# A change to a kernel

A Trainium2 kernel in Tile for eight cores. Each change is traced through the code before it is run; then its result is given, and at the end why.

## The inputs

From the reference program:

~~~python
D_MODEL = 1024
BATCH = 1
SEQ = 2048
DEPTH = 1
GRID_W = 64
CTX_LEN = 256
HG_DK = 128
HG_HEADS = (D_MODEL // 2) // HG_DK
HG_DV = (D_MODEL // 2) // HG_HEADS
HG_WIDTH = HG_HEADS * HG_DV
RET_HEADS = 4
RET_DK = (D_MODEL // 2) // RET_HEADS
RET_DV = RET_DK
RET_WIDTH = RET_HEADS * RET_DV
MIX_WIDTH = HG_WIDTH + RET_WIDTH
CHUNK = 64
D_FF = ((8 * D_MODEL // 3 + 127) // 128) * 128
CONV_W = 3
ROPE_THETA = 10000.0
EPS = 1e-6
IN_SIZES = (HG_HEADS * HG_DK, HG_WIDTH, HG_HEADS * HG_DK, HG_HEADS * HG_DK, HG_WIDTH,
            RET_HEADS * RET_DK, RET_HEADS * RET_DK, RET_WIDTH, RET_WIDTH)
IN_WIDTH = sum(IN_SIZES)
IN_OFFSETS = tuple(sum(IN_SIZES[:i + 1]) for i in range(len(IN_SIZES) - 1))
kernel_name = 'hymba_hgrn2_retention_convffn_dit_block'
_drawn_inputs = setup_float32
def setup_float32(seed: int = 0) -> dict:
    key = jax.random.key(0)
    ks = jax.random.split(key, 19)
    f32 = jnp.float32
    def nrm(k, shape, s):
        return jax.random.normal(k, shape, f32) * s
    x = nrm(ks[0], (BATCH, SEQ, D_MODEL), 1.0)
    c = nrm(ks[1], (BATCH, D_MODEL), 1.0)
    ctx = nrm(ks[2], (BATCH, CTX_LEN, D_MODEL), 1.0)
    c_ctx = nrm(ks[3], (D_MODEL,), 1.0)
    w_mod = nrm(ks[4], (DEPTH, D_MODEL, 6 * D_MODEL), 0.5 * D_MODEL ** -0.5)
    b_mod = nrm(ks[5], (DEPTH, 6 * D_MODEL), 0.02)
    norm1_g = 1.0 + nrm(ks[6], (DEPTH, D_MODEL), 0.02)
    w_in = nrm(ks[7], (DEPTH, D_MODEL, IN_WIDTH), D_MODEL ** -0.5)
    hgrn_lb = nrm(ks[8], (2, DEPTH + 1, HG_HEADS * HG_DK), 0.1)
    hgrn_norm_g = 1.0 + nrm(ks[9], (DEPTH, HG_WIDTH), 0.02)
    base = jnp.log(2.0 ** (5.0 + jnp.arange(RET_HEADS, dtype=f32)) - 1.0)
    ret_decay = base + nrm(ks[10], (DEPTH, 2, RET_HEADS), 0.01)
    ret_norm_g = 1.0 + nrm(ks[11], (DEPTH, RET_WIDTH), 0.02)
    w_out = nrm(ks[12], (DEPTH, MIX_WIDTH, D_MODEL), MIX_WIDTH ** -0.5)
    norm2_g = 1.0 + nrm(ks[13], (DEPTH, D_MODEL), 0.02)
    w_up = nrm(ks[14], (DEPTH, D_MODEL, 2 * D_FF), D_MODEL ** -0.5)
    conv_w = nrm(ks[15], (DEPTH, CONV_W, D_FF), CONV_W ** -0.5)
    conv_b = nrm(ks[16], (DEPTH, D_FF), 0.01)
    w_down = nrm(ks[17], (DEPTH, D_FF, D_MODEL), D_FF ** -0.5)
    final_g = 1.0 + nrm(ks[18], (D_MODEL,), 0.02)
    return {'x': x, 'c': c, 'ctx': ctx, 'c_ctx': c_ctx, 'w_mod': w_mod, 'b_mod': b_mod,
            'norm1_g': norm1_g, 'w_in': w_in, 'hgrn_lb': hgrn_lb, 'hgrn_norm_g': hgrn_norm_g,
            'ret_decay': ret_decay, 'ret_norm_g': ret_norm_g, 'w_out': w_out, 'norm2_g': norm2_g,
            'w_up': w_up, 'conv_w': conv_w, 'conv_b': conv_b, 'w_down': w_down, 'final_g': final_g}
def setup_float32(seed=0):
    import zlib
    import numpy as np
    out = dict(_drawn_inputs(seed))
    spreads = {}
    factors = {'ctx': 3.39,
     'c_ctx': 3.307,
     'norm1_g': 5.401,
     'hgrn_lb': 3.385,
     'hgrn_norm_g': 8.0,
     'ret_norm_g': 8.0,
     'norm2_g': 8.0,
     'conv_b': 8.0,
     'final_g': 2.899}
    for name, (base, spread) in spreads.items():
        noise = np.random.default_rng([zlib.crc32(name.encode()), seed]).standard_normal(out[name].shape)
        drawn = base * np.exp(spread * noise) if base else spread * noise
        out[name] = __import__('jax').numpy.asarray(drawn.astype(out[name].dtype))
    for name, factor in factors.items():
        out[name] = (out[name] * factor).astype(out[name].dtype)
    return out
def setup_inputs():
    return {k: jnp.asarray(v).astype(jnp.bfloat16) for k, v in setup_float32(0).items()}
~~~

## The kernel

This version passes the check below. Parts that the changes do not touch are left out, as marked.

~~~python
import math
import numpy as np
import ml_dtypes
import concourse.bass as bass
from concourse import mybir
F32 = mybir.dt.float32
BF = mybir.dt.bfloat16
U8 = mybir.dt.uint8
ACTF = mybir.ActivationFunctionType
ALU = mybir.AluOpType
GROUPS = [list(range(8))]
D = 1024
# ... lines 13 to 37 left out
def _consts(nc):
# ... lines 39 to 44 left out
    cb = np.concatenate([np.eye(n), np.ones((n, n)), trf, trb, tgt_f, tgt_b], 1).astype(ml_dtypes.bfloat16)
# ... lines 46 to 53 left out
    cf = np.concatenate([relf, relb, mf, mb, tqf, tqb, posc], 1).astype(np.float32)
    sl = p[:, None] % 32
    tl = np.arange(32)[None, :]
    um = np.concatenate([(sl <= tl), (sl >= tl)], 1).astype(np.uint8)
    sel = np.zeros((16, 16 + 6 * 128), np.float32)
# ... lines 59 to 61 left out
    for i in range(2):
        sel[i, 16 + (4 + i) * 128 : 16 + (5 + i) * 128] = 1.0
# ... lines 64 to 69 left out
    rope = np.stack([np.cos(ang), np.sin(ang), -np.sin(ang)], 1).astype(np.float32)
    rope = rope.reshape(8, 2, 128, 192).transpose(0, 2, 1, 3).reshape(8, 128, 384)
    halo = np.zeros((8, 16, 2), np.float32)
    for c in range(8):
        if c > 0:
            halo[c, 8 + c - 1, 0] = 1.0
        if c < 7:
            halo[c, c + 1, 1] = 1.0
# ... lines 78 to 80 left out
    return dict(
        idn=nc.inline_tensor(np.ascontiguousarray(cb[:, :128]), name="c_idn"),
        cb=nc.inline_tensor(np.ascontiguousarray(cb[:, 128:]), name="c_cb"),
        cf=nc.inline_tensor(np.ascontiguousarray(cf), name="c_cf"),
        um=nc.inline_tensor(np.ascontiguousarray(um), name="c_um"),
        sel=nc.inline_tensor(sel, name="c_sel"),
        rope=nc.inline_tensor(np.concatenate([rope, hind], 2).reshape(1024, 386), name="c_rope"),
        halo=nc.inline_tensor(halo.reshape(128, 2).astype(ml_dtypes.bfloat16), name="c_halo"),
    )
def kernel(tc, ins, outs):
    nc = tc.nc
    V, S, T, P, Y = nc.vector, nc.scalar, nc.tensor, nc.gpsimd, nc.sync
    E = mybir.EngineType
    out = outs[0]
    pid = nc.partition_id()
    cons = _consts(nc)
    act = S.activation
    bc = lambda a, shape: a.broadcast_to(shape)
    with (
        tc.sbuf_pool(name="keep", bufs=1) as kp,
        tc.sbuf_pool(name="slabs", bufs=7) as slabs,
        tc.manual_schedule(engines={E.PE, E.Activation, E.Pool, E.SP}),
    ):
        mix = tc.sbuf_pool(name="mix", bufs=1)
        psA = tc.psum_pool(name="psA", bufs=1)
        mp = mix.__enter__()
        pp = psA.__enter__()
        early = tc.sbuf_pool(name="early", bufs=1)
# ... lines 109 to 114 stand in the diff
        ident = kp.tile([128, 128], BF, name="ident")[:]
        Y.dma_start(ident, cons["idn"][:, :])
        wmv = ins["w_mod"][0].rearrange("(k p) n -> p k n", p=128)
        wm = []
        for i in range(4):
            t_ = ep.tile([128, 2, 768], BF, name=f"wm{i}")
            Y.dma_start(t_[:], wmv[:, 2 * i : 2 * i + 2, :])
            wm += [t_[:, 0, :], t_[:, 1, :]]
        rd = mp.tile([128, 8], BF, name="rd")
        P.dma_start(rd[:], ins["ret_decay"].rearrange("l a b -> (l a b)").partition_broadcast(128))
        lbr = ep.tile([2, 2, 512], BF, name="lbr")
        P.dma_start(lbr[:], ins["hgrn_lb"][:, :, :])
# ... lines 127 to 133 stand in the diff
        P.dma_start(prm[8:16, :], ins["norm2_g"].rearrange("l (k p) -> (l k) p", p=128))
        P.dma_start(prm[16:20, :], ins["hgrn_norm_g"].rearrange("l (k p) -> (l k) p", p=128))
# ... lines 136 to 185 stand in the diff
        hind = rope[:, 384:386]
        rp = rope[:, 0:384].rearrange("p (b c f) -> p b c f", b=2, c=3)
        epsb = kp.tile([128, 1], F32, name="epsb")
        V.memset(epsb[:], EPS)
        zer = mp.tile([128, 128], BF, name="zer")
        V.memset(zer[:], 0.0)
        g1b = kp.tile([128, D], BF, name="g1b")
        g2b = kp.tile([128, D], BF, name="g2b")
        prmT = kp.tile([128, 112], F32, name="prmT")
        g05 = kp.tile([128, 8], F32, name="g05")
# ... lines 196 to 206 stand in the diff
        cx = ep.tile([128, 16], F32, name="cx")
        act(cth[:], pst[:], ACTF.Tanh, scale=0.5)
        V.tensor_copy(cx[:], pst[:])
        scT = ep.tile([128, 8, 2], BF, name="scT")
        V.scalar_tensor_tensor(
            out=scT[:].rearrange("p k w -> p w k"), in0=cth[:].rearrange("p (w k) -> p w k", w=2), scalar=1.0,
            in1=cx[:].rearrange("p (w k) -> p w k", w=2), op0=ALU.add, op1=ALU.mult)
        lth = ep.tile([2, 512], F32, name="lth")
        V.tensor_tensor(lth[:], lbr[:, 1, :], lbr[:, 0, :], op=ALU.subtract)
        act(lth[:], lth[:], ACTF.Tanh, scale=0.5)
        V.tensor_scalar(lth[:], lth[:], 1.0, -0.25, op0=ALU.add, op1=ALU.mult)
        lg = mp.tile([128, 8], F32, name="lg")
        V.tensor_scalar(lg[:], rd[:], -80.0, None, op0=ALU.max)
        act(lg[:], lg[:], ACTF.Exp, scale=-1.0)
        act(lg[:], lg[:], ACTF.Ln, bias=1.0)
        V.tensor_scalar(lg[:], lg[:], -1.0, None, op0=ALU.mult)
        psm = [bank(F32, (2, 512)), bank(F32, (2, 256))]
        for k in range(8):
            T.matmul(psm[0][:], lhsT=scT[:, k, :], rhs=wm[k][:, 0:512], start=k == 0, stop=k == 7)
            T.matmul(psm[1][:], lhsT=scT[:, k, :], rhs=wm[k][:, 512:768], start=k == 0, stop=k == 7)
# ... lines 227 to 237 stand in the diff
            V.tensor_scalar(rw[:, i, :], lg[:, d * 4 : d * 4 + 4], posc[:, c : c + 1], None, op0=ALU.mult)
        rD2 = mp.tile([128, 8], F32, name="rD2")
        act(rD2[:], lg[:], ACTF.Exp, scale=256.0)
        act(rw[:], rw[:], ACTF.Exp)
        gq = mp.tile([128, 2, 4, 256], BF, name="gq")
        em = ep.tile([128, 2, 4, 128], F32, name="em")
# ... lines 244 to 257 stand in the diff
        P.tensor_tensor(rmask[:], em[:, 0], em[:, 1], op=ALU.add)
        nh1 = mp.tile([128, 2, 512], F32, name="nh1", tag="nh")
        for d in range(2):
            ps = bank()
            T.matmul(ps[:], lhsT=sel[0:2, 16 + (4 + d) * 128 : 16 + (5 + d) * 128], rhs=lth[:], start=True, stop=True)
            V.tensor_copy(nh1[:, d, :], ps[:])
        psp = bank(BF, (128, 112))
        T.transpose(psp[:], prm[:], ident[0:112, 0:112])
        V.tensor_copy(prmT[:], psp[:])
# ... lines 267 to 274 stand in the diff
            V.tensor_scalar(cn[:, b, :], ctxb[:, b, :], rs1[:, 2 + b : 3 + b], None, op0=ALU.mult)
        xps = {}
        for nm, src in (("x", xn), ("c", cn)):
            for b in range(2):
                ps = pp.tile([128, 8, 128], BF, name="o_" + nm + str(b), tag="o" + str((nm == "c") * 2 + b), bufs=1)
                for k in range(8):
                    T.transpose(ps[:, k, :], src[:, b, k * 128 : k * 128 + 128], ident)
                xps[nm, b] = ps
        psT = bank(F32, (128, 6, 16))
        for i in range(6):
            T.matmul(psT[:, i, :], lhsT=modall[:, i * 128 : i * 128 + 128], rhs=sel[:, 0:16], start=True, stop=True)
        V.tensor_copy(modT[:].rearrange("p (r i) w -> p i r w", i=6), psT[:].rearrange("p i (r w) -> p i r w", w=2))
        A1 = mp.tile([128, 8, 2], F32, name="A1")
        V.scalar_tensor_tensor(out=A1[:], in0=modT[:, 8:16, :], scalar=1.0, in1=bc(prmT[:, 0:8].unsqueeze(2), (128, 8, 2)), op0=ALU.add, op1=ALU.mult)
        V.scalar_tensor_tensor(out=A2[:], in0=modT[:, 32:40, 0], scalar=1.0, in1=prmT[:, 8:16], op0=ALU.add, op1=ALU.mult)
# ... lines 290 to 308 stand in the diff
        wk_cm = tc.sbuf_pool(name="wk", bufs=3, reuse_waits="tile")
        wk = wk_cm.__enter__()
        def wf():
            return wk.tile([128, 512], F32, name="wf", tag="wf", bufs=4)
        def wb():
            return wk.tile([128, 512], BF, name="wb", tag="wb", bufs=5)
        h4 = lambda t: t[:].rearrange("p (h c) -> p h c", h=4)
# ... lines 316 to 322 stand in the diff
        voff = hoff + (pid & 1) * 64
        CO = {"ff": (0, 128, hoff), "fb": (128, 128, hoff), "rk": (256, 128, hoff), "hi": (384, 64, voff), "rv": (448, 64, voff)}
        psC = [pp.tile([128, 512], F32, name=f"psC{b}", tag=f"o{b}", bufs=1) for b in range(2)]
        def proj_ctx(f):
# ... lines 327 to 333 stand in the diff
        nhc = mp.tile([128, 2, 128], F32, name="nhc")
        rwc = mp.tile([128, 4], F32, name="rwc")
        V.tensor_copy(nhc[:], nh1[:, :, bass.ds(hoff, 128)])
        V.tensor_copy(rwc[:], rw[:, 2:6, bass.ds(ph, 1)].rearrange("p a b -> p (a b)"))
        for d in range(2):
            for b in range(2):
                ps = proj_tok(dirs[d], b)
                th = wf()
                act(th[:], ps[:], ACTF.Tanh, scale=0.5)
# ... lines 343 to 346 left out
                P.tensor_copy(km[d, b][:], kf[:])
        proj_ctx("ff")
        proj_ctx("fb")
        ckfs, ckm, clf = {}, {}, {}
        for b in range(2):
            ct = wf()[:, 0:256]
            act(ct, psC[b][:, 0:256], ACTF.Tanh, scale=0.5)
# ... lines 354 to 356 left out
            P.tensor_copy(ckm[b][:], ckfs[b])
        for d in range(2):
            for b in range(2):
                lf[d, b] = mp.tile([128, 512], BF, name=f"lf{d}{b}")
                act(lf[d, b][:], kfs[d, b][:], ACTF.Ln, scale=-1.0, bias=1.0)
        for b in range(2):
            clf[b] = mp.tile([128, 256], BF, name=f"clf{b}")
            act(clf[b][:], ckfs[b], ACTF.Ln, scale=-1.0, bias=1.0)
        vh, vr, rk = {}, {}, {}
        for b in range(2):
            ps = proj_tok("hi", b)
            vh[b] = mp.tile([128, 512], BF, name=f"vh{b}")
            V.tensor_copy(vh[b][:], ps[:])
        proj_ctx("hi")
        def rope_tok(ps, b, dst):
            pv = ps[:].rearrange("p (h g s f) -> p h g s f", h=4, g=2, s=2)
            cs = [rp[:, b, i, :].rearrange("p (g f) -> p g f", g=2).unsqueeze(1).broadcast_to((128, 4, 2, 32)) for i in range(3)]
# ... lines 374 to 376 left out
            for s_ in range(2):
                V.tensor_tensor(t1[:, :, :, s_, :], pv[:, :, :, s_, :], cs[0], op=ALU.mult)
# ... lines 379 to 381 left out
        for b in range(2):
            ps = proj_tok("rk", b)
            rk[b] = mp.tile([128, 512], BF, name=f"rk{b}")
# ... lines 385 to 395 left out
        snd = mp.tile([128, 8, 264], BF, name="snd", tag="snd")
# ... lines 397 to 404 left out
        def local_state(ty, d, b, n, kk, v, dec):
            psL = bank()
            for h in range(4):
                hs = slice(h * 128, h * 128 + 128)
                T.matmul(psL[:, hs], lhsT=kk[:, hs], rhs=v[:, hs], start=True, stop=True)
            if n == 0:
                Lnear[ty, d] = mp.tile([128, 512], BF, name=f"ln{ty}{d}")
                act(Lnear[ty, d][:], psL[:], ACTF.Copy)
            else:
                o = (128 if ty == "r" else 0) + d * 64
                for h in range(4):
                    hs = slice(h * 128, h * 128 + 128)
                    V.scalar_tensor_tensor(
                        out=snd[:, 2 * h : 2 * h + 2, o : o + 64],
                        in0=Lnear[ty, d][:, hs].rearrange("p (a v) -> p a v", a=2), scalar=dec[:, h : h + 1],
                        in1=psL[:, hs].rearrange("p (a v) -> p a v", a=2), op0=ALU.mult, op1=ALU.add)
# ... lines 421 to 423 left out
        ps_rv = [proj_tok("rv", 0)]
# ... lines 425 to 428 left out
        ps_rv.append(proj_tok("rv", 1))
        for b in range(2):
            vr[b] = mp.tile([128, 512], BF, name=f"vr{b}")
            act(vr[b][:], ps_rv[b][:], ACTF.Copy)
        khr = {}
        for (d, b) in ORD:
            khr[d, b] = lp.tile([128, 512], BF, name=f"khr{d}{b}", tag=f"khr{d}{b}")
            P.tensor_tensor(h4(khr[d, b]), h4(rk[b]), bc(rw[:, d, :].unsqueeze(2), (128, 4, 128)), op=ALU.mult)
        proj_ctx("rv")
# ... lines 438 to 442 left out
        local_state("r", 1, 0, 1, khr[1, 0], vr[0], rw[:, 7, :])
        Dcol = mp.tile([128, 4, 2, 4], F32, name="Dcol")
        for d in range(2):
            V.tensor_tensor(Dcol[:, :, :, d], bc(Dt[:, d, 0, :].unsqueeze(2), (128, 4, 2)), bc(Dt[:, d, 1, :].unsqueeze(2), (128, 4, 2)), op=ALU.mult)
            V.tensor_copy(Dcol[:, :, :, 2 + d], bc(rD2[:, d * 4 : d * 4 + 4].unsqueeze(2), (128, 4, 2)))
# ... lines 448 to 458 stand in the diff
            V.tensor_copy(cv[b][:], psC[b][:, 384:512])
            crk[b] = mp.tile([128, 2, 128], BF, name=f"crk{b}")
            for d in range(2):
                V.tensor_scalar(crk[b][:, d, :], psC[b][:, 256:384], rwc[:, d * 2 + b : d * 2 + b + 1], None, op0=ALU.mult)
            ps = bank(F32, (128, 256))
            for d in range(2):
                ds_ = slice(d * 128, d * 128 + 128)
                cross = (d == 0 and b == 0) or (d == 1 and b == 1)
                T.matmul(ps[:, ds_], lhsT=tgt[d], rhs=clf[b][:, ds_], start=True, stop=not cross)
                if cross:
                    T.matmul(ps[:, ds_], lhsT=ones_b, rhs=clf[1 - b][:, ds_], start=False, stop=True)
            ce = wb()[:, 0:256]
# ... lines 471 to 476 stand in the diff
        for b in range(2):
            ps = proj_tok("rq", b)
            rqs[b] = wb()
            rope_tok(ps, b, rqs[b][:])
        def proj_ch(f, hp):
            ps = bank(F32, (128, 2, 256))
# ... lines 483 to 489 stand in the diff
            for b in range(2):
                T.matmul(psS[:, d, :], lhsT=cke[b][:, d * 128 : d * 128 + 128], rhs=cv[b][:, 0:64], start=b == 0, stop=b == 1)
        for d in range(2):
            for b in range(2):
                T.matmul(psS[:, 2 + d, :], lhsT=crk[b][:, d, :], rhs=cv[b][:, 64:128], start=b == 0, stop=b == 1)
        Sch = mp.tile([128, 8, 4, 64], F32, name="Sch", tag="sch")
        for ty in range(4):
            V.tensor_copy(Sch[:, 0 if ty % 2 == 0 else 7, ty, :], psS[:, ty, :])
        hqT = lp.tile([128, 4, 256], BF, name="hqT", tag="kf01")
        for hp in range(2):
            ps = proj_ch("hq", hp)
            act(hqT[:, hp * 2 : hp * 2 + 2, :], ps[:], ACTF.Copy)
        Dr = mp.tile([128, 8, 4], F32, name="Dr")
        V.tensor_tensor(Dr[:], rcv[:, :, 256:260], rcv[:, :, 260:264], op=ALU.add)
        for i in range(7):
# ... lines 505 to 519 stand in the diff
        rqd = gq
        a16 = [lp.tile([128, 4, 128], BF, name=f"at{b}", tag=f"khr{b}{b}") for b in range(2)]
        dg = [lp.tile([128, 2, 4, 32], F32, name=f"dg{b}", tag=f"khr{b}{1 - b}") for b in range(2)]
        for b in range(2):
# ... lines 524 to 527 left out
        def k_trans(d, b):
            pt = bank(BF, (128, 4, 128))
            for h in range(4):
                T.transpose(pt[:, h, :], km[d, b][:, h * 128 : h * 128 + 128], ident)
            t_ = wb()
            act(t_[:], pt[:].rearrange("p h t -> p (h t)"), ACTF.Copy)
            kT[d, b] = h4(t_)
        variants = {}
        def attn_var(d, b, h):
            ps = bank()
            T.matmul(ps[:], lhsT=lf[d, b][:, h * 128 : h * 128 + 128], rhs=tri[d], start=True, stop=True)
            ex = wk.tile([128, 5, 128], BF, name="ex")
            act(ex[:, 0:4, :].rearrange("p v t -> p (v t)"), ps[:], ACTF.Exp)
            act(ex[:, 4, :], ps[:, 128:256], ACTF.Exp, scale=-1.0)
            V.tensor_scalar(ex[:, 1:5:3, :], ex[:, 1:5:3, :], 1e30, None, op0=ALU.min)
            q4 = qall[:, d, b, h]
            V.tensor_tensor(q4, ex[:, 0:4, :], bc(hqT[:, h, b * 128 : b * 128 + 128].unsqueeze(1), (128, 4, 128)), op=ALU.mult)
            k3 = wk.tile([128, 3, 128], BF, name="k3")
            V.tensor_tensor(k3[:], ex[:, 2:5, :], bc(kT[d, b][:, h, :].unsqueeze(1), (128, 3, 128)), op=ALU.mult)
# ... lines 547 to 549 left out
        def attn_mm(d, b, h):
            q4, k3 = variants[d, b, h]
            for j in range(4):
                js = slice(32 * j, 32 * j + 32)
                T.matmul(psDG[js, b, d, h, :], lhsT=k3[:, 2, js], rhs=q4[:, 1, js], start=True, stop=True, skip_group_check=True)
# ... lines 555 to 558 left out
            for (j, kv_, t0, t1, qv_) in offs:
                js = slice(32 * j, 32 * j + 32)
                T.matmul(psAT[b][js, h, t0:t1], lhsT=k3[:, kv_, js], rhs=q4[:, qv_, t0:t1], start=False, stop=True, skip_group_check=True)
        def attn_close(b):
            act(a16[b][:], psAT[b][:], ACTF.Copy)
# ... lines 564 to 612 left out
        for d in range(2):
            fs, ls = slice(128 - d * 128, 256 - d * 128), slice(d * 128, d * 128 + 128)
            V.tensor_tensor(rql[:, d], rqT[:, :, fs], gq[:, d, :, ls], op=ALU.mult)
            V.tensor_tensor(rqd[:, d], rqT[:], gq[:, d], op=ALU.mult)
        for c in range(8):
            w_ = wo[c // 4][:, c % 4, :]
            P.tensor_tensor(w_, w_, g1b[:], op=ALU.mult)
        ras = {}
        for b in range(2):
            bs = slice(b * 128, b * 128 + 128)
            ps = bank(F32, (128, 4, 128))
            for h in range(4):
                T.matmul(ps[:, h, :], lhsT=rkT[:, h, bs], rhs=rqT[:, h, bs], start=True, stop=True)
            ras[b] = wb()
            V.tensor_tensor(h4(ras[b]), ps[:], rmask[:], op=ALU.mult)
        oT = {}
        for ty in ("h", "r"):
            for hp in range(2):
                tg_ = {("h", 0): "o0", ("h", 1): "o1", ("r", 0): "o2", ("r", 1): "o3"}[ty, hp]
                oT[ty, hp] = pp.tile([128, 2, 256], F32, name=f"oT{ty}{hp}", tag=tg_, bufs=1)
        for ty in ("h", "r"):
            v = vh if ty == "h" else vr
            for hp in range(2):
                for hh in range(2):
                    h = hp * 2 + hh
                    hs = slice(h * 128, h * 128 + 128)
                    for b in range(2):
                        bs = slice(b * 128, b * 128 + 128)
                        at = a16[b][:, h, :] if ty == "h" else h4(ras[b])[:, h, :]
                        T.matmul(oT[ty, hp][:, hh, bs], lhsT=v[b][:, hs], rhs=at, start=hh == 0 and b == 0, stop=False, skip_group_check=True)
                    for d in range(2):
                        bs = slice(128 - d * 128, 256 - d * 128)
                        ql = qall[:, d, 1 - d, h, 0, :] if ty == "h" else rql[:, d, h, :]
                        T.matmul(oT[ty, hp][:, hh, bs], lhsT=Lnear[ty, d][:, hs], rhs=ql, start=False, stop=False, skip_group_check=True)
        sv = sin[:].rearrange("p (h a) (t v) -> p h a t v", a=2, t=4)
        Sn = {}
        Sall = mp.tile([128, 4, 8, 128], BF, name="Sall", tag="sch")
        for ti, ty in enumerate(("h", "r")):
            for d in range(2):
# ... lines 652 to 658 stand in the diff
                for hh in range(2):
                    h = hp * 2 + hh
                    for d in range(2):
                        if ty == "r":
                            T.matmul(oT[ty, hp][:, hh, :], lhsT=Sn[ty, d][:, h, :], rhs=rqd[:, d, h, :], start=False, stop=d == 1, skip_group_check=True)
                        else:
                            for b in range(2):
                                q_ = qall[:, d, b, h, 0, :] if b == d else qfar[:, d, h, :]
                                T.matmul(oT[ty, hp][:, hh, b * 128 : b * 128 + 128], lhsT=Sn[ty, d][:, h, :], rhs=q_, start=False, stop=d == 1, skip_group_check=True)
                of = oT[ty, hp][:].rearrange("p h t -> p (h t)")
                sq = wb()
                if ty == "h":
                    ho = wf()
                    V.scalar_tensor_tensor(out=ho[:], in0=gth[:, hp * 2 : hp * 2 + 2, :].rearrange("p h t -> p (h t)"), scalar=1.0, in1=of, op0=ALU.add, op1=ALU.mult)
                    act(sq[:], ho[:], ACTF.Square)
                    hos[hp] = ho
                else:
                    act(sq[:], of, ACTF.Square)
                sqs[ty, hp] = sq
        for ty in ("h", "r"):
            for hp in range(2):
                ps = bank()
                T.matmul(ps[:], lhsT=ones_b, rhs=sqs[ty, hp][:], start=True, stop=True)
                rst = wf()
                rstd_of(rst[:], ps[:], 512.0 if ty == "h" else 128.0)
                for hh in range(2):
# ... lines 685 to 694 stand in the diff
            for n in range(2):
# ... lines 696 to 721 stand in the diff
        psH = bank(F32, (128, 8, 2))
        for k in range(8):
            T.matmul(psH[:, k, :], lhsT=hal[:, k * 128 : k * 128 + 128], rhs=halo[:], start=True, stop=True)
        hsh = mp.tile([128, 8, 2], F32, name="hsh")
# ... lines 726 to 732 stand in the diff
            tc.sbuf_pool(name="ffn", bufs=1, reuse_waits="tile") as fp,
            tc.sbuf_pool(name="fwk", bufs=3, reuse_waits="tile") as fw,
            tc.sbuf_pool(name="slabs2", bufs=6, reuse_waits="tile") as slabs2,
# ... lines 736 to 741 stand in the diff
                n = min(4, 22 - 4 * i)
                t_ = pool.tile([128, 4, 1024], BF, name=f"wd{i}", tag="slab")
                Y.dma_start(t_[:, 0:n, :], wdv[:, 4 * i : 4 * i + n, :])
                for j in range(n):
                    wd[4 * i + j] = t_[:, j, :]
            load_down(0, slabs2)
            load_up(5, slabs)
            load_down(1, slabs2)
            load_up(6, slabs)
            load_up(7, slabs2)
            load_down(2, slabs2)
            load_up(8, slabs2)
            load_down(3, slabs2)
            load_up(9, slabs)
            load_down(4, slabs)
            load_up(10, slabs)
            load_down(5, slabs)
# ... lines 759 to 762 left out
            def down(i, b):
                for n in range(2):
                    T.matmul(acc[b, n][:], lhsT=actT[:, i, b * 128 : b * 128 + 128], rhs=wd[i][:, n * 512 : n * 512 + 512], start=i == 0, stop=i == 21)
            for i in range(22):
# ... lines 767 to 776 stand in the diff
                V.scalar_tensor_tensor(out=ca[:], in0=pg[:, 1:257], scalar=cw(1), in1=ca[:], op0=ALU.mult, op1=ALU.add)
                V.scalar_tensor_tensor(out=ca[:], in0=pg[:, 2:258], scalar=cw(2), in1=ca[:], op0=ALU.mult, op1=ALU.add)
                sl = fw.tile([128, 256], F32, name="sl")
                act(sl[:], ca[:], ACTF.Silu)
                V.tensor_tensor(actT[:, i, :], sl[:], pu[:], op=ALU.mult)
                if i >= 2:
                    down(i - 2, 0)
            down(20, 0)
# ... lines 785 to 794 stand in the diff
                    ns = slice(n * 512, n * 512 + 512)
                    tm = fw.tile([128, 512], F32, name="tm", bufs=2)
                    V.tensor_tensor(tm[:], acc[b, n][:], g2b[:, ns], op=ALU.mult)
                    V.tensor_tensor(x2[:, b, ns], tm[:], x2[:, b, ns], op=ALU.add)
                    act(jk[:], x2[:, b, ns], ACTF.Square, accum_out=st[:, 10 + n : 11 + n])
# ... lines 800 to 808 stand in the diff
~~~

## The check

Each version is built for the chip and then run in the instruction-level simulator with its race detector on. The run must end, and the outputs must be finite and agree with the reference within bounds. A version can fail by a data race, a semaphore race, a deadlock, NaN or inf, wrong values, a read of memory that it has not written, or a refusal by the build. The simulator fills memory that was never written with NaN and refuses most reads of bytes that still belong to an earlier tile. Tile gives a tile its slot at its first write; tiles of one tag take their slots in the order in which the code first writes them, while other ready work may be reordered; a deadlock over slots is found when the kernel is built. The race detector takes semaphore waits and drains, with what follows from them, as order. Queue order serves between TensorE's matmuls and transposes, except in the row-tile case below; on another engine it does not order a compute instruction's write after an earlier compute instruction's read, whatever the distance. It also counts as data races, when nothing orders them, two engines on one PSUM bank and 32-partition quadrant, reads included; two matmuls from different row tiles of one tiling mode into one bank and quadrant; and two Pool instructions in which different Q7 cores both read or both write the same 16 partitions, the cores being counted from each operand's start partition. A wait on an engine's compute instruction covers its earlier compute instructions. Most reads of SBUF or PSUM bytes last written under another tensor's name are refused, padding included.

## Change 1, to the kernel above

~~~diff
--- before.py
+++ after.py
@@ -109,6 +109,12 @@
         ep = early.__enter__()
         def bank(dt=F32, shape=(128, 512)):
             return pp.tile(list(shape), dt, name="mm", tag="mm", bufs=4)
+        modall = kp.tile([16, 768], F32, name="modall")
+        rcv = mp.tile([128, 8, 264], BF, name="rcv")
+        sin = mp.tile([128, 8, 256], BF, name="sin")
+        hal = mp.tile([16, D], BF, name="hal")
+        coll = tc.collective(replica_groups=GROUPS, shared_outs=[modall[:], rcv[:], sin[:], hal[:]], sems=4)
+        cc = coll.__enter__()
         pc = ep.tile([16, 128], BF, name="pc")
         Y.dma_start(pc[0:8, :], ins["c"].rearrange("b (k p) -> (b k) p", p=128))
         Y.dma_start(pc[8:16, :], ins["c_ctx"].rearrange("(k p) -> k p", p=128))
@@ -127,7 +133,7 @@
         bm = ep.tile([2, 768], BF, name="bm")
         P.dma_start(bm[0:1, :], ins["b_mod"][:, :])
         P.dma_start(bm[1:2, :], ins["b_mod"][:, :])
-        sel = ep.tile([16, 16 + 768], F32, name="sel")
+        sel = mp.tile([16, 16 + 768], F32, name="sel")
         P.dma_start(sel[:], cons["sel"][:, :])
         prm = ep.tile([112, 128], BF, name="prm")
         P.dma_start(prm[0:8, :], ins["norm1_g"].rearrange("l (k p) -> (l k) p", p=128))
@@ -136,50 +142,31 @@
         P.dma_start(prm[20:24, :], ins["ret_norm_g"].rearrange("l (k p) -> (l k) p", p=128))
         P.dma_start(prm[24:90, :], ins["conv_w"].rearrange("l j (k p) -> (l j k) p", p=128))
         P.dma_start(prm[90:112, :], ins["conv_b"].rearrange("l (k p) -> (l k) p", p=128))
-        cf = ep.tile([128, 4 * 128 + 512 + 8], F32, name="cf")
-        Y.dma_start(cf[:], cons["cf"][:, :])
         xb = kp.tile([128, 2, D], BF, name="xb")
         Y.dma_start(xb[:], ins["x"][0].rearrange("(b p) d -> p b d", p=128))
         ctxb = ep.tile([128, 2, D], BF, name="ctxb")
         Y.dma_start(ctxb[:], ins["ctx"][0].rearrange("(b p) d -> p b d", p=128))
+        cf = ep.tile([128, 4 * 128 + 512 + 8], F32, name="cf")
+        Y.dma_start(cf[:], cons["cf"][:, :])
         winv = ins["w_in"][0].rearrange("(k p) n -> p k n", p=128)
         W = {}
+        slab0 = slabs.tile([128, 8, 512], BF, name="w_ff", tag="slab")
         def load_in(f):
-            W[f] = slabs.tile([128, 8, 512], BF, name="w_" + f, tag="slab")
+            W[f] = slab0 if f == "ff" else slabs.tile([128, 8, 512], BF, name="w_" + f, tag="slab")
             Y.dma_start(W[f][:], winv[:, :, OFF[f] * 512 : OFF[f] * 512 + 512])
-        load_in("ff")
-        load_in("fb")
         cb = kp.tile([128, 128 * 11], BF, name="cb")
-        Y.dma_start(cb[:], cons["cb"][:, :])
-        load_in("hi")
         rope = mp.tile([128, 386], F32, name="rope")
-        Y.dma_start(rope[:], cons["rope"][bass.ds(pid * 128, 128), :])
-        load_in("rk")
-        load_in("rv")
         um = mp.tile([128, 2, 32], U8, name="um")
-        Y.dma_start(um[:], cons["um"][:, :].rearrange("p (a b) -> p a b", a=2))
-        load_in("rq")
-        load_in("hq")
         halo = kp.tile([16, 2], BF, name="halo")
-        Y.dma_start(halo[:], cons["halo"][bass.ds(pid * 16, 16), :])
         fgb = kp.tile([128, D], BF, name="fgb")
-        Y.dma_start(fgb[:], ins["final_g"][:].partition_broadcast(128))
-        load_in("hg")
-        load_in("rg")
         wo = []
         wov = ins["w_out"][0].rearrange("(c p) n -> p c n", p=128)
-        for i in range(2):
-            t_ = slabs.tile([128, 4, 1024], BF, name=f"wo{i}", tag="slab")
-            Y.dma_start(t_[:], wov[:, i * 4 : i * 4 + 4, :])
-            wo.append(t_)
         wuv = ins["w_up"][0].rearrange("(k p) n -> p k n", p=128)
         wu = {}
         def load_up(s_, pool):
             wu[s_] = pool.tile([128, 8, 512], BF, name=f"wu{s_}", tag="slab")
             Y.dma_start(wu[s_][:, :, 0:256], wuv[:, :, s_ * 256 : s_ * 256 + 256])
             Y.dma_start(wu[s_][:, :, 256:512], wuv[:, :, 2816 + s_ * 256 : 2816 + s_ * 256 + 256])
-        for s_ in range(5):
-            load_up(s_, slabs)
         ones_b = cb[:, 0:128]
         tri = [cb[:, 128:640], cb[:, 640:1152]]
         tgt = [cb[:, 1152:1280], cb[:, 1280:1408]]
@@ -196,11 +183,10 @@
         modT = kp.tile([128, 48, 2], F32, name="modT")
         A2 = kp.tile([128, 8], F32, name="A2")
         x2 = kp.tile([128, 2, D], F32, name="x2")
-        hx2T = kp.tile([128, 8, 258], BF, name="hx2T")
+        hx2h = [kp.tile([128, 4, 258], BF, name=f"hx2T{i}") for i in range(2)]
         st = kp.tile([128, 16], F32, name="st")
         def rstd_of(dst, src, n):
-            act(dst, src, ACTF.Sqrt, scale=1.0 / n, bias=epsb[:])
-            V.reciprocal(dst, dst)
+            act(dst, src, ACTF.Abs_reciprocal_sqrt, scale=1.0 / n, bias=epsb[:])
         pst = bank(BF, (128, 16))
         T.transpose(pst[:], pc[:], ident[0:16, 0:16])
         cth = ep.tile([128, 16], F32, name="cth")
@@ -227,11 +213,37 @@
         modrow = ep.tile([2, 768], F32, name="modrow")
         V.scalar_tensor_tensor(out=modrow[:, 0:512], in0=psm[0][:], scalar=0.5, in1=bm[:, 0:512], op0=ALU.mult, op1=ALU.add)
         V.scalar_tensor_tensor(out=modrow[:, 512:768], in0=psm[1][:], scalar=0.5, in1=bm[:, 512:768], op0=ALU.mult, op1=ALU.add)
-        modall = ep.tile([16, 768], F32, name="modall")
-        with tc.collective(replica_groups=GROUPS, shared_outs=[modall[:]], sems=1) as cc:
-            (recv,) = cc.sems
-            inc = cc.remote_dma_broadcast_einops(modall[:], modrow[:], remote_sem=recv, repeat="R p f -> S (R p) f")
-            cc.wait_inc(recv, inc, acquire=[modall[:]])
+        inc = cc.remote_dma_broadcast_einops(modall[:], modrow[:], remote_sem=cc.sems[0], repeat="R p f -> S (R p) f")
+        cc.wait_inc(cc.sems[0], inc, acquire=[modall[:]])
+        V.tensor_copy(slab0[0:1, 0, 0:1], modrow[0:1, 767:768])
+        for f in ("ff", "fb"):
+            load_in(f)
+        Y.dma_start(cb[:], cons["cb"][:, :])
+        load_in("hi")
+        Y.dma_start(rope[:], cons["rope"][bass.ds(pid * 128, 128), :])
+        load_in("rk")
+        load_in("rv")
+        Y.dma_start(um[:], cons["um"][:, :].rearrange("p (a b) -> p a b", a=2))
+        load_in("rq")
+        load_in("hq")
+        Y.dma_start(halo[:], cons["halo"][bass.ds(pid * 16, 16), :])
+        Y.dma_start(fgb[:], ins["final_g"][:].partition_broadcast(128))
+        load_in("hg")
+        load_in("rg")
+        for i in range(2):
+            t_ = slabs.tile([128, 4, 1024], BF, name=f"wo{i}", tag="slab")
+            Y.dma_start(t_[:], wov[:, i * 4 : i * 4 + 4, :])
+            wo.append(t_)
+        for s_ in range(5):
+            load_up(s_, slabs)
+        junk = ep.tile([128, D], BF, name="junk")
+        junk2 = ep.tile([128, D], BF, name="junk2")
+        act(junk[:], xb[:, 0, :], ACTF.Square, accum_out=st[:, 0:1])
+        V.scalar_tensor_tensor(out=junk2[:], in0=xb[:, 1, :], scalar=1.0, in1=xb[:, 1, :], op0=ALU.mult, op1=ALU.mult, accum_out=st[:, 1:2])
+        act(junk[:], ctxb[:, 0, :], ACTF.Square, accum_out=st[:, 2:3])
+        V.scalar_tensor_tensor(out=junk2[:], in0=ctxb[:, 1, :], scalar=1.0, in1=ctxb[:, 1, :], op0=ALU.mult, op1=ALU.mult, accum_out=st[:, 3:4])
+        rs1 = ep.tile([128, 4], F32, name="rs1")
+        rstd_of(rs1[:], st[:, 0:4], D)
         posc = cf[:, 1024:1032]
         rw = mp.tile([128, 8, 4], F32, name="rw")
         for i, (d, c) in enumerate(((0, 0), (1, 1), (0, 2), (0, 3), (1, 4), (1, 5), (0, 6), (1, 6))):
@@ -244,14 +256,7 @@
         for d in range(2):
             for h in range(4):
                 act(em[:, d, h, :], cf[:, d * 128 : d * 128 + 128], ACTF.Exp, scale=lg[:, d * 4 + h : d * 4 + h + 1])
-        junk = ep.tile([128, D], BF, name="junk")
-        junk2 = ep.tile([128, D], BF, name="junk2")
-        act(junk[:], xb[:, 0, :], ACTF.Square, accum_out=st[:, 0:1])
-        V.scalar_tensor_tensor(out=junk2[:], in0=xb[:, 1, :], scalar=1.0, in1=xb[:, 1, :], op0=ALU.mult, op1=ALU.mult, accum_out=st[:, 1:2])
-        act(junk[:], ctxb[:, 0, :], ACTF.Square, accum_out=st[:, 2:3])
-        V.scalar_tensor_tensor(out=junk2[:], in0=ctxb[:, 1, :], scalar=1.0, in1=ctxb[:, 1, :], op0=ALU.mult, op1=ALU.mult, accum_out=st[:, 3:4])
-        rs1 = ep.tile([128, 4], F32, name="rs1")
-        rstd_of(rs1[:], st[:, 0:4], D)
+                act(gq[:, d, h, :], cf[:, 512 + d * 256 : 768 + d * 256], ACTF.Exp, scale=lg[:, d * 4 + h : d * 4 + h + 1])
         for d in range(2):
             P.tensor_tensor(em[:, d], em[:, d], bc(cf[:, 256 + d * 128 : 384 + d * 128].unsqueeze(1), (128, 4, 128)), op=ALU.mult)
         rmask = mp.tile([128, 4, 128], F32, name="rmask", tag="rmask")
@@ -267,8 +272,10 @@
         V.tensor_scalar(g05[:], prmT[:, 16:24], 0.5, None, op0=ALU.mult)
         xn = ep.tile([128, 2, D], BF, name="xn")
         cn = ep.tile([128, 2, D], BF, name="cn")
-        hxT = mp.tile([128, 8, 256], BF, name="hxT")
-        hcT = mp.tile([128, 8, 256], BF, name="hcT", tag="hc")
+        hxh = [mp.tile([128, 4, 256], BF, name=f"hxT{i}") for i in range(2)]
+        hch = [mp.tile([128, 4, 256], BF, name=f"hcT{i}", tag=f"hc{i}") for i in range(2)]
+        hxT = lambda k, sl: hxh[k // 4][:, k % 4, sl]
+        hcT = lambda k, sl: hch[k // 4][:, k % 4, sl]
         for b in range(2):
             V.tensor_scalar(xn[:, b, :], xb[:, b, :], rs1[:, b : b + 1], None, op0=ALU.mult)
         for b in range(2):
@@ -290,19 +297,11 @@
         for (nm, dstT, w) in (("x", hxT, 0), ("c", hcT, 1)):
             for b in range(2):
                 for k in range(8):
-                    dst = dstT[:, k, b * 128 : b * 128 + 128]
-                    if k % 2:
+                    dst = dstT(k, slice(b * 128, b * 128 + 128))
+                    if k >= 4:
                         act(dst, xps[nm, b][:, k, :], ACTF.Identity, scale=A1[:, k, w : w + 1], bias=modT[:, k, w : w + 1])
                     else:
                         V.tensor_scalar(dst, xps[nm, b][:, k, :], A1[:, k, w : w + 1], modT[:, k, w : w + 1], op0=ALU.mult, op1=ALU.add)
-        for gi, gb in ((0, g1b), (2, g2b)):
-            for (i, c0, c1, o) in ((gi, 512, 768, 0), (gi + 1, 0, 256, 256), (gi + 1, 256, 768, 512)):
-                ps = bank(F32, (128, c1 - c0))
-                T.matmul(ps[:], lhsT=sel[:, 16 + i * 128 : 144 + i * 128], rhs=modall[:, c0:c1], start=True, stop=True)
-                V.tensor_copy(gb[:, o : o + c1 - c0], ps[:])
-        for d in range(2):
-            for h in range(4):
-                act(gq[:, d, h, :], cf[:, 512 + d * 256 : 768 + d * 256], ACTF.Exp, scale=lg[:, d * 4 + h : d * 4 + h + 1])
         early.__exit__(None, None, None)
         late = tc.sbuf_pool(name="late", bufs=1, reuse_waits="tile")
         lp = late.__enter__()
@@ -316,7 +315,7 @@
         def proj_tok(f, b):
             ps = bank()
             for k in range(8):
-                T.matmul(ps[:], lhsT=hxT[:, k, b * 128 : b * 128 + 128], rhs=W[f][:, k, :], start=k == 0, stop=k == 7)
+                T.matmul(ps[:], lhsT=hxT(k, slice(b * 128, b * 128 + 128)), rhs=W[f][:, k, :], start=k == 0, stop=k == 7)
             return ps
         ph = nc.s_assert_within(pid >> 1, 0, 3, skip_runtime_bounds_check_because="the core index is below 8")
         hoff = ph * 128
@@ -327,7 +326,7 @@
             o, w, off = CO[f]
             for b in range(2):
                 for k in range(8):
-                    T.matmul(psC[b][:, o : o + w], lhsT=hcT[:, k, b * 128 : b * 128 + 128], rhs=W[f][:, k, bass.ds(off, w)],
+                    T.matmul(psC[b][:, o : o + w], lhsT=hcT(k, slice(b * 128, b * 128 + 128)), rhs=W[f][:, k, bass.ds(off, w)],
                              start=f == "ff" and k == 0, stop=k == 7, skip_group_check=True)
         km, lf, kfs = {}, {}, {}
         dirs = ("ff", "fb")
@@ -448,11 +447,8 @@
         Dc = Dcol[:].rearrange("p h a t -> p (h a) t")
         V.tensor_copy(snd[:, :, 256:260], Dc)
         V.tensor_tensor(snd[:, :, 260:264], Dc, snd[:, :, 256:260], op=ALU.subtract)
-        rcv = mp.tile([128, 8, 264], BF, name="rcv")
-        with tc.collective(replica_groups=GROUPS, shared_outs=[rcv[:]], sems=1) as cc:
-            (recv,) = cc.sems
-            inc = cc.remote_dma_broadcast_einops(rcv[:], snd[:], remote_sem=recv, rearrange="R p S f -> S p R f")
-            cc.wait_inc(recv, inc, acquire=[rcv[:]])
+        inc = cc.remote_dma_broadcast_einops(rcv[:], snd[:], remote_sem=cc.sems[1], rearrange="R p S f -> S p R f")
+        cc.wait_inc(cc.sems[1], inc, acquire=[rcv[:]])
         cke, cv, crk = {}, {}, {}
         for b in range(2):
             cv[b] = mp.tile([128, 128], BF, name=f"cv{b}")
@@ -471,6 +467,11 @@
             act(ce, ps[:], ACTF.Exp)
             cke[b] = mp.tile([128, 256], BF, name=f"cke{b}")
             V.tensor_tensor(cke[b][:], ckm[b][:], ce, op=ALU.mult)
+        for gi, gb in ((0, g1b), (2, g2b)):
+            for (i, c0, c1, o) in ((gi, 512, 768, 0), (gi + 1, 0, 256, 256), (gi + 1, 256, 768, 512)):
+                ps = bank(F32, (128, c1 - c0))
+                T.matmul(ps[:], lhsT=sel[:, 16 + i * 128 : 144 + i * 128], rhs=modall[:, c0:c1], start=True, stop=True)
+                act(gb[:, o : o + c1 - c0], ps[:], ACTF.Copy)
         rqT = lp.tile([128, 4, 256], BF, name="rqT", tag="kf00")
         rkT = lp.tile([128, 4, 256], BF, name="rkT", tag="kf11")
         rqs = {}
@@ -483,7 +484,7 @@
             for hh in range(2):
                 h = hp * 2 + hh
                 for k in range(8):
-                    T.matmul(ps[:, hh, :], lhsT=W[f][:, k, h * 128 : h * 128 + 128], rhs=hxT[:, k, :], start=k == 0, stop=k == 7)
+                    T.matmul(ps[:, hh, :], lhsT=W[f][:, k, h * 128 : h * 128 + 128], rhs=hxT(k, slice(0, 256)), start=k == 0, stop=k == 7)
             return ps
         psS = bank(F32, (128, 4, 64))
         for d in range(2):
@@ -505,15 +506,12 @@
             for ty in range(4):
                 c = i if ty % 2 == 0 else 7 - i
                 nx = c + 1 if ty % 2 == 0 else c - 1
-                V.scalar_tensor_tensor(out=Sch[:, nx, ty, :], in0=Sch[:, c, ty, :], scalar=Dr[:, c, ty : ty + 1],
+                (P if ty % 2 else V).scalar_tensor_tensor(out=Sch[:, nx, ty, :], in0=Sch[:, c, ty, :], scalar=Dr[:, c, ty : ty + 1],
                                        in1=rcv[:, c, ty * 64 : ty * 64 + 64], op0=ALU.mult, op1=ALU.add)
         sout = mp.tile([128, 8, 256], BF, name="sout", tag="snd")
         V.tensor_copy(sout[:], Sch[:].rearrange("p c t v -> p c (t v)"))
-        sin = mp.tile([128, 8, 256], BF, name="sin")
-        with tc.collective(replica_groups=GROUPS, shared_outs=[sin[:]], sems=1) as cc:
-            (recv,) = cc.sems
-            inc = cc.remote_dma_broadcast_einops(sin[:], sout[:], remote_sem=recv, rearrange="R p S f -> S p R f")
-            cc.wait_inc(recv, inc, acquire=[sin[:]])
+        inc = cc.remote_dma_broadcast_einops(sin[:], sout[:], remote_sem=cc.sems[2], rearrange="R p S f -> S p R f")
+        cc.wait_inc(cc.sems[2], inc, acquire=[sin[:]])
         qall = lp.tile([128, 2, 2, 4, 4, 128], BF, name="qall")
         qfar = lp.tile([128, 2, 4, 128], BF, name="qfar")
         rql = lp.tile([128, 2, 4, 128], BF, name="rql")
@@ -652,7 +650,7 @@
                 sn = Sall[:, 2 * ti + d, 0:4, :]
                 (V.tensor_copy if d else S.copy)(sn.rearrange("p h (a v) -> p h a v", a=2), sv[:, :, :, 2 * ti + d, :])
                 Sn[ty, d] = sn
-        mixT = mp.tile([128, 8, 256], BF, name="mixT", tag="hc")
+        mixh = [mp.tile([128, 4, 256], BF, name=f"mixT{i}", tag=f"hc{i}") for i in range(2)]
         sqs, hos = {}, {}
         for ty in ("h", "r"):
             for hp in range(2):
@@ -685,10 +683,10 @@
                     h = hp * 2 + hh
                     fs = slice(hh * 256, hh * 256 + 256)
                     if ty == "h":
-                        V.scalar_tensor_tensor(out=mixT[:, h, :], in0=hos[hp][:, fs], scalar=g05[:, h : h + 1], in1=rst[:, fs], op0=ALU.mult, op1=ALU.mult)
+                        V.scalar_tensor_tensor(out=mixh[0][:, h, :], in0=hos[hp][:, fs], scalar=g05[:, h : h + 1], in1=rst[:, fs], op0=ALU.mult, op1=ALU.mult)
                     else:
                         P.tensor_tensor(rst[:, fs], rst[:, fs], rgs[:, h, :], op=ALU.mult)
-                        V.tensor_tensor(mixT[:, 4 + h, :], oT[ty, hp][:, hh, :], rst[:, fs], op=ALU.mult)
+                        V.tensor_tensor(mixh[1][:, h, :], oT[ty, hp][:, hh, :], rst[:, fs], op=ALU.mult)
         xn2 = mp.tile([128, 2, D], BF, name="xn2", tag="nh")
         rs2 = mp.tile([128, 2], F32, name="rs2")
         for b in range(2):
@@ -696,26 +694,25 @@
                 ps = bank()
                 ns = slice(n * 512, n * 512 + 512)
                 for c in range(8):
-                    T.matmul(ps[:], lhsT=mixT[:, c, b * 128 : b * 128 + 128], rhs=wo[c // 4][:, c % 4, ns], start=c == 0, stop=c == 7)
+                    T.matmul(ps[:], lhsT=mixh[c // 4][:, c % 4, b * 128 : b * 128 + 128], rhs=wo[c // 4][:, c % 4, ns], start=c == 0, stop=c == 7)
                 V.tensor_tensor(x2[:, b, ns], ps[:], xb[:, b, ns], op=ALU.add)
                 jk2 = wb()
                 act(jk2[:], x2[:, b, ns], ACTF.Square, accum_out=st[:, 4 + b * 2 + n : 5 + b * 2 + n])
             V.tensor_tensor(st[:, 8 + b : 9 + b], st[:, 4 + 2 * b : 5 + 2 * b], st[:, 5 + 2 * b : 6 + 2 * b], op=ALU.add)
             rstd_of(rs2[:, b : b + 1], st[:, 8 + b : 9 + b], D)
             V.tensor_scalar(xn2[:, b, :], x2[:, b, :], rs2[:, b : b + 1], None, op0=ALU.mult)
-        hal = mp.tile([16, D], BF, name="hal", tag="rmask")
-        with tc.collective(replica_groups=GROUPS, shared_outs=[hal[:]], sems=1) as cc:
-            (recv,) = cc.sems
-            i1 = cc.remote_dma_broadcast_einops(hal[0:8, :], xn2[0:1, 0, :], remote_sem=recv, repeat="R p f -> S (R p) f")
-            i2 = cc.remote_dma_broadcast_einops(hal[8:16, :], xn2[127:128, 1, :], remote_sem=recv, repeat="R p f -> S (R p) f")
-            cc.wait_inc(recv, i1 + i2, acquire=[hal[:]])
+        recv = cc.sems[3]
+        i1 = cc.remote_dma_broadcast_einops(hal[0:8, :], xn2[0:1, 0, :], remote_sem=recv, repeat="R p f -> S (R p) f")
+        i2 = cc.remote_dma_broadcast_einops(hal[8:16, :], xn2[127:128, 1, :], remote_sem=recv, repeat="R p f -> S (R p) f")
+        cc.wait_inc(recv, i1 + i2, acquire=[hal[:]])
+        coll.__exit__(None, None, None)
         for b in range(2):
             ps = bank(BF, (128, 8, 128))
             for k in range(8):
                 T.transpose(ps[:, k, :], xn2[:, b, k * 128 : k * 128 + 128], ident)
             for k in range(8):
-                dst = hx2T[:, k, 1 + b * 128 : 129 + b * 128]
-                if k % 2:
+                dst = hx2h[k // 4][:, k % 4, 1 + b * 128 : 129 + b * 128]
+                if k >= 4:
                     act(dst, ps[:, k, :], ACTF.Identity, scale=A2[:, k : k + 1], bias=modT[:, 24 + k, 0:1])
                 else:
                     V.tensor_scalar(dst, ps[:, k, :], A2[:, k : k + 1], modT[:, 24 + k, 0:1], op0=ALU.mult, op1=ALU.add)
@@ -726,7 +723,8 @@
         hh2 = mp.tile([128, 8, 2], F32, name="hh2")
         V.tensor_tensor(hsh[:], bc(modT[:, 24:32, 0:1], (128, 8, 2)), bc(hind.unsqueeze(1), (128, 8, 2)), op=ALU.mult)
         V.tensor_tensor(hh2[:], psH[:], bc(A2[:].unsqueeze(2), (128, 8, 2)), op=ALU.mult)
-        V.tensor_tensor(hx2T[:, :, 0:258:257], hh2[:], hsh[:], op=ALU.add)
+        for i in range(2):
+            V.tensor_tensor(hx2h[i][:, :, 0:258:257], hh2[:, i * 4 : i * 4 + 4], hsh[:, i * 4 : i * 4 + 4], op=ALU.add)
         for cm in (wk_cm, late, psA, mix):
             cm.__exit__(None, None, None)
         with (
@@ -736,6 +734,10 @@
             tc.psum_pool(name="psF", bufs=1, reuse_waits="tile") as pf,
         ):
             actT = fp.tile([128, 22, 256], BF, name="actT")
+            ob = fp.tile([128, 2, D], BF, name="ob")
+            allo = fp.tile([128, 8, 2, D], BF, name="allo")
+            coll = tc.collective(replica_groups=GROUPS, shared_outs=[allo[:, :, 0, :], allo[:, :, 1, :]], sems=2)
+            cc = coll.__enter__()
             wdv = ins["w_down"][0].rearrange("(i p) n -> p i n", p=128)
             wd = {}
             def load_down(i, pool):
@@ -767,10 +769,10 @@
                 s_, ii = i // 2, i % 2
                 pu = pf.tile([128, 256], F32, name="pu", bufs=2)
                 for k in range(8):
-                    T.matmul(pu[:], lhsT=wu[s_][:, k, 256 + ii * 128 : 384 + ii * 128], rhs=hx2T[:, k, 1:257], start=k == 0, stop=k == 7)
+                    T.matmul(pu[:], lhsT=wu[s_][:, k, 256 + ii * 128 : 384 + ii * 128], rhs=hx2h[k // 4][:, k % 4, 1:257], start=k == 0, stop=k == 7)
                 pg = pf.tile([128, 258], F32, name="pg", bufs=2)
                 for k in range(8):
-                    T.matmul(pg[:], lhsT=wu[s_][:, k, ii * 128 : ii * 128 + 128], rhs=hx2T[:, k, :], start=k == 0, stop=k == 7)
+                    T.matmul(pg[:], lhsT=wu[s_][:, k, ii * 128 : ii * 128 + 128], rhs=hx2h[k // 4][:, k % 4, :], start=k == 0, stop=k == 7)
                 ca = fw.tile([128, 256], F32, name="ca")
                 cw = lambda j: prmT[:, 24 + j * 22 + i : 25 + j * 22 + i]
                 act(ca[:], pg[:, 0:256], ACTF.Identity, scale=cw(0), bias=prmT[:, 90 + i : 91 + i])
@@ -785,10 +787,8 @@
             down(21, 0)
             for i in range(22):
                 down(i, 1)
-            ob = fp.tile([128, 2, D], BF, name="ob")
             rs3 = fp.tile([128, 2], F32, name="rs3")
             jk = fp.tile([128, 512], BF, name="jk")
-            allo = fp.tile([128, 8, 2, D], BF, name="allo")
             ov = out[0].rearrange("(r b p) d -> p r b d", r=8, b=2)
             for b in range(2):
                 for n in range(2):
@@ -800,9 +800,8 @@
                 V.tensor_tensor(st[:, 12 + b : 13 + b], st[:, 10:11], st[:, 11:12], op=ALU.add)
                 rstd_of(rs3[:, b : b + 1], st[:, 12 + b : 13 + b], D)
                 V.scalar_tensor_tensor(out=ob[:, b, :], in0=x2[:, b, :], scalar=rs3[:, b : b + 1], in1=fgb[:], op0=ALU.mult, op1=ALU.mult)
-                with tc.collective(replica_groups=GROUPS, shared_outs=[allo[:, :, b, :]], sems=1) as cc:
-                    (recv,) = cc.sems
-                    inc = cc.remote_dma_broadcast_einops(allo[:, :, b, :], ob[:, b, :], remote_sem=recv, repeat="R p f -> S p R f")
-                    cc.wait_inc(recv, inc, acquire=[allo[:, :, b, :]])
+                inc = cc.remote_dma_broadcast_einops(allo[:, :, b, :], ob[:, b, :], remote_sem=cc.sems[b], repeat="R p f -> S p R f")
+                cc.wait_inc(cc.sems[b], inc, acquire=[allo[:, :, b, :]])
                 for q in range(2):
                     (Y if q else S).dma_start(ov[:, q * 4 : q * 4 + 4, b, :], allo[:, q * 4 : q * 4 + 4, b, :])
+            coll.__exit__(None, None, None)
~~~

### Trace

1. The hunks in order.
 - a: `modall` (kp), `rcv`, `sin`, `hal` (mp) are made at the start; one `tc.collective` with `sems=4` spans them.
 - b: `sel` moves from `ep` to `mp`; the `cf` load follows xb and ctxb.
 - c: `slab0` is made early; the slab, cb, rope, um, halo and fgb loads move below the first broadcast.
 - d: `hx2T` becomes `hx2h[0..1]`; `rstd_of` becomes one `Abs_reciprocal_sqrt`.
 - e: the first broadcast uses `cc.sems[0]`; a one-element copy goes into `slab0`; the statistics move up.
 - f: the `gq` exponentials move up; `hxT`, `hcT` become half tiles, those of `hcT` with tags `hc0`, `hc1`.
 - g: the g1b/g2b matmuls move below `cke`, copied by ScalarE.
 - h: broadcasts two and three use `sems[1]`, `sems[2]`; half of the Sch scan goes to Pool.
 - i: `mixT` becomes `mixh`; the halo exchange uses `sems[3]`, then `coll.__exit__`.
 - j: `ob`, `allo` and a `sems=2` collective open before the FFN.

2. Semaphore counts. `sems[0]` is raised by the modrow broadcast only and waited for `inc`. `sems[1]` and `sems[2]` likewise take one broadcast each. `sems[3]` takes `i1` into rows 0:8 and `i2` into rows 8:16, waited as `i1 + i2`. In the FFN, b=0 uses `cc.sems[0]` and b=1 `cc.sems[1]`. Can an increment from another exchange meet a wait? No name is used by two exchanges inside a collective, so each wait has one set of increments.

3. Could a peer write a shared buffer that still has another tenant? `modall` has its own default tag in `kp`. `rcv`, `sin` and `hal` have their own default tags in `mp`, a `bufs=1` pool open until the end of the first phase. `hal` formerly took tag `rmask`, which would have conflicted with early opening, and that tag is dropped from it. `allo` reuses memory of the closed pools, but its pool `fp` has `reuse_waits="tile"`, and the collective is opened after `for cm in (wk_cm, late, psA, mix)` has closed them. The handshake's own instructions are not printed, so nothing is held against it.

4. Send sources. `modrow` is in `ep`, which exits before `coll.__exit__`; `snd` gives its slot to `sout` through tag `snd` while the collective is open. Could the slot be rewritten while the send reads? Both are passed as operands of `remote_dma_broadcast_einops`, so they are accesses of Tile tiles, and Tile makes a release depend on all accessors. The printed lines give no access hidden from it.

5. Slab slots and SP order. SP is manually scheduled. The first slab write is now `V.tensor_copy(slab0[0:1, 0, 0:1], modrow[0:1, 767:768])`, and `load_in("ff")` picks `slab0`, so ff is still first of the tag. Then fb, hi, rk, rv, rq, hq fill seven slots. hg is the eighth and needs ff's slot. ff's last readers are `proj_tok("ff", b)` and `proj_ctx("ff")`, which need hx tiles and cb. cb is loaded before hg on SP. rope, um, halo and fgb also stand before hg. The last of the moved loads, wu4, is number 16 and waits for earlier slabs in the same way.

6. Can SP's wait on the copy close a cycle? The copy needs modrow; modrow needs `wm`, `pc` and ident (SP, all earlier), `bm` (Pool queue), matmuls, ScalarE's `Tanh` into `cth`, and VectorE. `psm` takes two of four `mm` banks, after `pst`. xb, ctxb and cf are loaded before the slabs. None of them follows a slab on SP, so no cycle. The copy leaves one element; the ff DMA overwrites the whole slab before a read, and Tile orders this write after write.

7. Lifetimes past `early.__exit__`. The moved g1b loop reads `sel` and `modall`: now in `mp` and `kp`, both open. `gq` reads `cf` in `ep`; that loop now stands before the exit. `rs1`, `junk`, `xn`, `cn` all stay inside. g1b is first read at `P.tensor_tensor(w_, w_, g1b[:]...)`, after the loop; g2b in the FFN. Column pieces 0:256, 256:512, 512:1024 cover each row.

8. PSUM in the g1b loop: six `mm` banks, each at most 512 fp32, each with its only reader on ScalarE. Trip 1 takes a bank, trip 5 needs trip 1's copy; ScalarE's queue holds only earlier code before it, `act(ce, ...)` among them. PE and ScalarE follow code order, so no slot cycle arises.

9. Half tiles. k=0 maps to half 0 row 0, k=3 to half 0 row 3, k=4 to half 1 row 0, k=7 to half 1 row 3. ScalarE writes k>=4, VectorE k<4, so each half has one engine. Both read one `xps` bank, a two-engine pair on one bank; Tile serializes same-bank pairs, so it is ordered. `mixh[0]` takes h = 0..3 for "h", `mixh[1]` h = 0..3 for "r"; the output matmul reads `mixh[c // 4][:, c % 4]` for c = 0..7, all written. Tags `hc0`, `hc1` hold 2048 bytes for both tenants; hch's last readers, `proj_ctx`, come before.

10. `hx2h`: interior columns 1:257 come from the transposes; `0:258:257` names 0 and 257, from `hh2[:, i * 4 : i * 4 + 4]`, shape (128,4,2). The pg matmul reads all 258. All bytes have a writer.

11. Sch on Pool. i=0: ty 0 and 2 on VectorE take chunk 0 to 1; ty 1 and 3 on Pool take 7 to 6. i=3: Pool takes 4 to 3. i=6: Pool takes 1 to 0. Seeds at chunk 7 are written by `V.tensor_copy`. Operands Sch, Dr and rcv are SBUF, so GpSimd's lack of PSUM does not matter. All start at partition 0 over 128 partitions, so core k reads and writes its own 16 partitions. Each step reads what the previous Pool step wrote, a dependency that Tile tracks. `sout` and later `Sall` (tag `sch`) wait on both engines. Is `scalar_tensor_tensor` legal on Pool? The Trainium skill does not say; its GPSIMD page gives ordinary fp32 elementwise work there, and no printed operand breaks a stated rule.

12. `Abs_reciprocal_sqrt`: computes 1/sqrt(|src/n + eps|), the former value since src is a sum of squares. The Trainium skill's ScalarE page warns of accuracy for `Rsqrt` and `Reciprocal`, and says nothing of this function. The result feeds bf16 tiles, which hides small errors. The source may be PSUM, which ScalarE reads.

13. Space. `keep` grows by modall's 3072 bytes and by 32 bytes of padding in `hx2h`. `mix` grows by sel's 784 × 4 = 3136 and hal's 2048. The late phase thus grows by 8288 bytes; several `mp` and `lp` tiles are in left-out lines, so its total cannot be formed. The FFN phase grows only by that growth of `keep`: slabs 57344, slabs2 49152, allo 32768, actT 11264, ob 4096, and kept tiles near 30 KB leave room in about 208 KiB.

14. Forecast: no certain fault stands. The riskiest new access is a peer's early write into `hal`, closed by its own tag in `mp` and one semaphore for each exchange. Residual doubts are the late phase's space and the Pool form of the scan. A pass is expected.

Verdict before the run: it passes the check (chance of passing: 74 in 100).

### Result

The version was refused by the build.

~~~text
ValueError: I-918: Engine Pool is invalid for TensorScalarPtr instruction. Must be DVE. A scalar_tensor_tensor runs only on the Vector engine (DVE), and the compiler refuses the program. Use nc.vector.scalar_tensor_tensor
~~~

## Trying a fix

The build names engine Pool and an instruction TensorScalarPtr, says that scalar_tensor_tensor must run on the DVE, and prints no tile and no line. Among the printed lines only the Sch scan sends that form to Pool, through `(P if ty % 2 else V).scalar_tensor_tensor`, which change 1 wrote in place of V. For ty 1 and 3 over i = 0..6 that is 14 Pool instructions. Step 11 asked whether the form is legal there and took it as legal. A repair that keeps this half on Pool has to supply Sch times Dr plus rcv in instructions that Pool accepts. The kernel already runs P.tensor_tensor with a broadcast fp32 operand for `khr`, and in place on `rst`. So a multiply and an in-place add keep half of the scan on Pool, which a plain return to V would not.

~~~diff
--- before.py
+++ after.py
@@ -507,5 +507,9 @@
                 c = i if ty % 2 == 0 else 7 - i
                 nx = c + 1 if ty % 2 == 0 else c - 1
-                (P if ty % 2 else V).scalar_tensor_tensor(out=Sch[:, nx, ty, :], in0=Sch[:, c, ty, :], scalar=Dr[:, c, ty : ty + 1],
+                if ty % 2:
+                    P.tensor_tensor(Sch[:, nx, ty, :], Sch[:, c, ty, :], bc(Dr[:, c, ty : ty + 1], (128, 64)), op=ALU.mult)
+                    P.tensor_tensor(Sch[:, nx, ty, :], Sch[:, nx, ty, :], rcv[:, c, ty * 64 : ty * 64 + 64], op=ALU.add)
+                    continue
+                V.scalar_tensor_tensor(out=Sch[:, nx, ty, :], in0=Sch[:, c, ty, :], scalar=Dr[:, c, ty : ty + 1],
                                        in1=rcv[:, c, ty * 64 : ty * 64 + 64], op0=ALU.mult, op1=ALU.add)
         sout = mp.tile([128, 8, 256], BF, name="sout", tag="snd")
~~~

No printed scalar_tensor_tensor is left on Pool. The 14 instructions become 28 of a form already in use, with the same fp32 arithmetic and no new tile. Every operand starts at partition 0, so each core keeps its own 16 partitions, and Tile orders the in-place add. The risk left is a fault that the refusal hid: the late phase's space, the open collective, or Abs_reciprocal_sqrt. These weigh more than the patch. Chance of passing: 73 in 100.

The patched version passed the check.

The pass confirms that the fused form on Pool was the refused instruction and that no second fault showed. The patch cures the fault and adds no order beyond what the in-place add needs. `ty` 1 and 3 stay on Pool, as change 1 intended, at the price of 28 instructions instead of 14. A plain return to `V` would also cure it, but give up that split. The patched version was not run on a chip.

## Why change 1 failed

The engine alone decides here: by the build's message, the fused multiply-and-add is an instruction for the Vector engine only, whatever its shapes, partitions and memories. Before change 1 the whole scan stood on `V`, which kept it legal. `tensor_tensor` was already accepted on Pool, as for `rmask`.

On a chip. The build refuses this version, so no program exists and nothing reaches a chip.

The trace in hindsight. Step 11 reached the right line and asked the deciding question, then closed it with "no printed operand breaks a stated rule": legality was assumed from the operands, although the engine decides it. The Trainium skill's GPSIMD page names `TENSOR_TENSOR`, `memset` and `tensor_copy` among that engine's work. That supports those forms, and it cannot be carried over to a fused one.

The printed code gave a sign as well. Every other printed `scalar_tensor_tensor` is on `V`, while the printed Pool compute lines use only `P.tensor_tensor` and `P.tensor_copy`. The changed line was therefore the first printed line of its kind on Pool. Step 14 listed the Pool form as a residual doubt, yet ranked it below an early write into `hal`.

Step 5's slab counts hold, but its statement that ff's last readers need cb is false: the matmuls of `proj_tok` and `proj_ctx` read only the hx or hc half tiles and `W[f]`, and no printed line that fills those tiles reads cb. The slip is harmless, since cb is loaded before hg anyway.

To carry over. When a change moves an instruction to another engine, treat the instruction's form as an operand to be checked: if no printed line that passed has that form on that engine, as with `scalar_tensor_tensor` on Pool here, and no stated rule allows it, count it as a live build refusal and weigh it in the forecast.
